# A change to a kernel

A Trainium2 kernel in raw Bass. Each change is traced through the code before it is run; then its result is given, and at the end why.

## The inputs

From the reference program:

~~~python
D_MODEL = 1024
BATCH = 1
SEQ = 512
DEPTH = 1
LRU_WIDTH = 512
LRU_BLOCKS = 8
LRU_BD = LRU_WIDTH // LRU_BLOCKS
LRU_C = 8.0
CONV_W = 4
DIFF_HEADS = 4
DIFF_HD = 64
DIFF_QBLK = 128
SWA_HEADS = 8
SWA_KV_HEADS = 2
SWA_GROUP = SWA_HEADS // SWA_KV_HEADS
SWA_HD = 64
WINDOW = 128
SWA_BLK = WINDOW
N_BRANCHES = 3
BRANCH_WIDTH = 512
REL_BUCKETS = 32
REL_MAX_DIST = 128
N_ATTN_HEADS = DIFF_HEADS + SWA_HEADS
N_EXPERTS = 32
TOP_K = 4
D_FF = 1024
SWIGLU_LIMIT = 7.0
SWIGLU_ALPHA = 1.702
MOE_BLK = 128
NORM_EPS = 1e-6
NEG_INF = -1e30
IN_SPLITS = (LRU_WIDTH, LRU_WIDTH,
             DIFF_HEADS * 2 * DIFF_HD, DIFF_HEADS * 2 * DIFF_HD, DIFF_HEADS * 2 * DIFF_HD,
             SWA_HEADS * SWA_HD, SWA_KV_HEADS * SWA_HD, SWA_KV_HEADS * SWA_HD,
             N_BRANCHES * D_MODEL)
IN_WIDTH = sum(IN_SPLITS)
DN_HEADS = 8
DN_HEAD_DIM = 64
DN_WIDTH = DN_HEADS * DN_HEAD_DIM
DN_CONV = 3
DN_CHUNK = 64
ATT_GROUPS = ((128, 1), (512, 4), (2048, 16))
N_GROUPS = 3
def setup_inputs(seed=0):
    out = dict(first_inputs(seed))
    for name, value in second_inputs(seed + 1).items():
        if name != "x":
            out[name + "_2"] = value
    return out
def setup_inputs(seed=0):
    import zlib
    import numpy as np
    out = dict(_drawn_inputs(seed))
    spreads = {}
    factors = {'norm_mix': 5.698,
     'norm_ffn': 2.866,
     'conv_b': 3.281,
     'lru_ba': 8.0,
     'lru_bx': 8.0,
     'diff_qnorm': 8.0,
     'diff_knorm': 8.0,
     'diff_lambda': 4.247,
     'diff_subln': 38.121,
     'swa_qnorm': 8.0,
     'swa_knorm': 8.0,
     'swa_sinks': 200.0,
     'b_router': 14.574,
     'b1': 8.0,
     'b2': 42.304,
     'dn_out_norm_w_2': 21.092,
     'attn_q_norm_w_2': 23.759,
     'attn_k_norm_w_2': 22.407,
     'norm2_w_2': 6.488}
    for name, (base, spread) in spreads.items():
        noise = np.random.default_rng([zlib.crc32(name.encode()), seed]).standard_normal(out[name].shape)
        drawn = base * np.exp(spread * noise) if base else spread * noise
        out[name] = jnp.asarray(drawn.astype(out[name].dtype))
    for name, factor in factors.items():
        out[name] = (out[name] * factor).astype(out[name].dtype)
    return out
~~~

## The kernel

This version passes the check below. Parts that the changes do not touch are left out, as marked.

~~~python
from contextlib import ExitStack, contextmanager
import math
import numpy as np
import concourse.bass as bass
from concourse import mybir
F32 = mybir.dt.float32
U32 = mybir.dt.uint32
I32 = mybir.dt.int32
F32R = mybir.dt.float32r
BF16 = mybir.dt.bfloat16
ACT = mybir.ActivationFunctionType
ALU = mybir.AluOpType
AX = mybir.AxisListType
P = 128
T = 512
TT = T // P
D = 1024
DK = D // P
# ... lines 19 to 97 left out
def pack_columns(i):
    def col(a):
        return np.asarray(a).reshape(-1, P).T
# ... lines 101 to 120 left out
    for name, (_, n) in COLS.items():
# ... lines 122 to 140 left out
class WeightRing:
    def __init__(self, nc, ctx):
        self.nc = nc
        self.buf, self.part = twin(nc, ctx, "weight_ring", [P, 12, UNIT_F])
        self.loaded = [ctx.enter_context(nc.semaphore(f"weights_loaded{s}")) for s in range(8)]
        self.used = ctx.enter_context(nc.semaphore("weights_used"))
        self.rounded = ctx.enter_context(nc.semaphore("weights_rounded"))
        self.split = ctx.enter_context(nc.semaphore("weights_split"))
# ... lines 149 to 151 left out
        self.done = {"act": 0, "dve": 0}
# ... lines 153 to 155 left out
    def restart(self, at):
        self.base = self.issued = self.taken = self.done["act"] = self.done["dve"] = at
# ... lines 158 to 168 left out
    def view(self, where, slot, dims):
        return where[:, slot, 0:dims[0] * dims[1]].rearrange("p (a b) -> p a b", a=dims[0])
    def slot(self, t):
        return (t - self.base) % self.slots
    def hi_slot(self, t):
        return self.slots + (t - self.base) % (self.slots // 2)
    def landed(self, t):
        return 16 * sum(len(self.units[u][0]) if isinstance(self.units[u][0], list) else 1
                        for u in range(self.base, t + 1) if self.slot(u) == self.slot(t))
    def load(self, sp, n):
        for _ in range(n):
# ... lines 180 to 183 left out
            s = self.slot(t)
            if t - self.base >= self.slots:
                sp.wait_ge(self.used, t - self.base - self.slots + 1)
            view = self.view(self.buf, s, dims)
            if isinstance(source, list):
                w = dims[1] // len(source)
                for g, part in enumerate(source):
                    sp.dma_start(view[:, :, w * g:w * g + w], part).then_inc(self.loaded[s], 16)
            else:
                sp.dma_start(view, source).then_inc(self.loaded[s], 16)
            self.issued += 1
    def landed_before(self, sp):
        sp.nop().then_inc(self.loaded[self.slot(self.issued)], 16)
        self.issued += 1
    def settle(self, sp):
        for t in range(max(self.base, self.issued - self.slots), self.issued):
            sp.wait_ge(self.loaded[self.slot(t)], self.landed(t))
    def ahead(self, who, eng, upto):
        end = len(self.units) if self.limit is None else self.limit
        while self.done[who] <= upto and self.done[who] < end:
            t = self.done[who]
            n = self.size(t)
            full, lo = self.buf[:, self.slot(t), 0:n], self.part[:, self.slot(t), 0:n]
            hi = self.part[:, self.hi_slot(t), 0:n]
            if who == "act":
                eng.wait_ge(self.loaded[self.slot(t)], self.landed(t))
                if t - self.base >= self.slots // 2:
                    eng.wait_ge(self.used, t - self.base - self.slots // 2 + 1)
                self.nc.scalar.activation(hi, full, ACT.Copy).then_inc(self.rounded, 1)
            else:
                eng.wait_ge(self.rounded, t - self.base + 1)
                self.nc.vector.tensor_tensor(lo, full, hi, ALU.subtract).then_inc(self.split, 1)
            self.done[who] += 1
    def take(self, pe):
        t = self.taken
        self.taken += 1
        pe.wait_ge(self.split, t - self.base + 1)
        dims = self.units[t][1]
        return self.view(self.part, self.hi_slot(t), dims), self.view(self.part, self.slot(t), dims)
def cols_of(w, k, c0, n=P):
    return w[0][:, k, c0:c0 + n], w[1][:, k, c0:c0 + n]
def build(nc, a, out):
    ctx = ExitStack()
    with ctx:
        dma_ok = ctx.enter_context(nc.allow_non_contiguous_dma(reason="weight tiles are strided"))
        ring = WeightRing(nc, ctx)
        def sb(stack, name, shape, dt=F32):
            return stack.enter_context(nc.sbuf_tensor(name, shape, dt))
        x_tok, x_part = twin(nc, ctx, "x_tok", [P, TT, D])
        xn_tok, xn_part = twin(nc, ctx, "xn_tok", [P, TT, D])
# ... lines 234 to 236 left out
        small = sb(ctx, "small", [P, 64])
        ps = ctx.enter_context(nc.psum_tensor("ps", [P, 8, 512], F32))
        K = {}
# ... lines 240 to 243 left out
        ident, head_sum, ones = K["ident"], K["head_sum"], K["ones"]
        def col(name, j=0, n=1):
            base, _ = COLS[name]
            return cols[:, base + j:base + j + n]
        @contextmanager
        def stage(*names):
            with ExitStack() as s:
                sems = [s.enter_context(nc.semaphore(n)) for n in names]
                with nc.Block() as block:
                    yield [block] + sems
                nums = [x.num for x in sems]
                nc.all_engine_barrier(sems_to_clear=range(min(nums), max(nums) + 1))
# ... lines 256 to 260 left out
        ring.slots = 4
# ... lines 262 to 269 left out
        ring.add_pair(wide(w_in, 2560), DK, 512, by_rows=False)
# ... lines 271 to 311 left out
        mod_cols = sb(first_block, "mod_cols", [P, 48])
        gate_rows = sb(first_block, "gate_rows", [P, 2, D])
        def reset_ring():
            nums = [s.num for s in ring.loaded + [ring.used, ring.rounded, ring.split]]
            nc.all_engine_barrier(sems_to_clear=range(min(nums), max(nums) + 1))
        mixer = ctx.enter_context(ExitStack())
        hT_hi = sb(mixer, "hT_hi", [P, DK, T], F32R)
        a_scale, gains, minus_lam = small[:, 16:20], small[:, 32:34], small[:, 34:35]
        cond = sb(mixer, "cond", [P, DK])
# ... lines 321 to 345 stand in the diff
                act.wait_ge(small_loaded, 16)
                act.wait_ge(lam_abs, 1)
                nc.scalar.activation(small[:, 20:24], small[:, 20:24], ACT.Exp, scale=-1.0).then_inc(lam_exp, 1)
                act.wait_ge(lam_sums, 1)
                nc.scalar.activation(small[:, 36:38], small[:, 36:38], ACT.Exp).then_inc(lam_exps, 1)
                act.wait_ge(lam_exp, 1)
                nc.scalar.activation(small[:, 20:24], small[:, 20:24], ACT.Ln, bias=col("one")).then_inc(lam_ln, 1)
                for t in range(TT):
                    act.wait_ge(x_loaded[t], 16)
                    nc.scalar.activation(hT_hi[:, 2 * t:2 * t + 2, :].rearrange("p k n -> p (k n)"), x_tok[:, t, :], ACT.Square,
# ... lines 356 to 370 stand in the diff
                for c in range(1, DK):
                    dve.wait_ge(tile_loaded[c], 16)
                    dve.drain()
                    if c < DK - 1:
# ... lines 375 to 383 stand in the diff
                                                       ALU.mult, ALU.max).then_inc(lam_abs, 1)
                        nc.vector.tensor_scalar(key_gain[:, :], col("attn_qnorm"), HD ** -0.5, col("attn_knorm"), ALU.mult, ALU.mult)
                        nc.vector.tensor_scalar(gains[:, 0:1], col("diff_qnorm"), HD ** -0.5, col("diff_knorm"), ALU.mult, ALU.mult)
                        nc.vector.tensor_scalar(gains[:, 1:2], col("swa_qnorm"), HD ** -0.5, col("swa_knorm"), ALU.mult, ALU.mult)
                        lv = [col("diff_lambda", HD * j, HD) for j in range(4)]
                        nc.vector.tensor_tensor(lam_prod[:, 0, :], lv[0], lv[1], ALU.mult)
                        nc.vector.tensor_tensor(lam_prod[:, 1, :], lv[2], lv[3], ALU.mult)
                        dve.drain()
                        nc.vector.tensor_reduce(small[:, 36:38], lam_prod, AX.X, ALU.add).then_inc(lam_sums, 1)
                    if c == 5:
                        dve.wait_ge(lam_exps, 1)
                        nc.vector.tensor_tensor(minus_lam, small[:, 37:38], small[:, 36:37], ALU.subtract)
                        dve.drain()
                        nc.vector.tensor_scalar(minus_lam, minus_lam, -LAMBDA_INIT, None, ALU.add)
                        dve.wait_ge(lam_ln, 1)
                        nc.vector.tensor_scalar(small[:, 24:28], col("lru_lambda", 0, BC), -1.0, 0.0, ALU.mult, ALU.max)
                        dve.drain()
# ... lines 401 to 415 stand in the diff
            bank = lambda k: ps[:, banks[k % len(banks)], :]
            def root(act, halves):
                if halves:
                    act.wait_ge(summed, 1)
                nc.scalar.activation(small[:, 12:16], small[:, 8:12], ACT.Sqrt, scale=1.0 / D, bias=col("eps")).then_inc(rooted, 1)
            def factors(dve, halves):
                if halves:
                    nc.vector.tensor_tensor(small[:, 8:12], small[:, 0:4], small[:, 4:8], ALU.add).then_inc(summed, 1)
                dve.wait_ge(rooted, 1)
                nc.vector.reciprocal(small[:, 8:12], small[:, 12:16])
                dve.drain()
            def rows(dve):
                for t in range(TT):
                    nc.vector.tensor_scalar(xn_tok[:, t, :], x_tok[:, t, :], small[:, 8 + t:9 + t], None, ALU.mult).then_inc(rows_ready, 1)
            def turn(pe, k):
                if k == 0:
                    pe.wait_ge(rows_ready, TT)
                if k >= len(banks):
                    pe.wait_ge(lo_ready, k - len(banks) + 1)
                for t in range(TT):
                    last = nc.tensor.transpose(bank(k)[:, P * t:P * t + P], xn_tok[:, t, P * k:P * k + P], ident)
                last.then_inc(turned, 1)
            def to_hi(act, k):
                if shift is None:
                    act.wait_ge(turned, k + 1)
                    nc.scalar.activation(hi[:, k, :], bank(k), ACT.Identity, scale=scale(k), bias=0.0).then_inc(hi_ready, 1)
# ... lines 442 to 444 left out
                else:
                    act.wait_ge(turned, k + 1)
                    nc.scalar.activation(full[:, k, :], bank(k), ACT.Identity, scale=scale(k), bias=shift(k)).then_inc(full_ready, 1)
                    act.wait_ge(full_ready, k // 2 + 1)
                    nc.scalar.activation(hi[:, k, :], full[:, k, :], ACT.Copy).then_inc(hi_ready, 1)
            def to_lo(dve, k):
                if shift is None:
                    dve.wait_ge(hi_ready, k + 1)
                    nc.vector.scalar_tensor_tensor(lo[:, k, :], bank(k), scale(k), hi[:, k, :], ALU.mult, ALU.subtract).then_inc(lo_ready, 1)
                    return
                if k % 2:
                    dve.wait_ge(turned, k + 1)
                    nc.vector.tensor_scalar(full[:, k, :], bank(k), scale(k), shift(k), ALU.mult, ALU.add).then_inc(odd_ready, 1)
                dve.wait_ge(hi_ready, k + 1)
                nc.vector.tensor_tensor(lo[:, k, :], full[:, k, :], hi[:, k, :], ALU.subtract).then_inc(lo_ready, 1)
            return root, factors, rows, turn, to_hi, to_lo
        in_ring = lambda x: x[:, 6:8, :].rearrange("p s n -> p (s n)").rearrange("p (k t) -> p k t", k=DK)
        hT_full, hT_lo = in_ring(ring.buf), in_ring(ring.part)
# ... lines 463 to 465 left out
        x_flat = x_tok[:, :, :].rearrange("p t d -> p (t d)")
        xn_flat = xn_tok[:, :, :].rearrange("p t d -> p (t d)")
        def chan(buf, at_, n=BC, w=T):
            return buf[:, at_:at_ + n * w].rearrange("p (c t) -> p c t", c=n)
# ... lines 470 to 477 left out
        bias_rows = nc.dram_tensor("bias_rows", (N_BIAS_HEADS, TOEP), F32)
        bias_room = ring.buf[:, 8:12, :].rearrange("p s n -> p (s n)")
        shift_d = bias_room[:, 0:2048].rearrange("p (h x) -> p h x", h=4)
        shift_s = bias_room[:, 2048:4096].rearrange("p (h x) -> p h x", h=8)
        onehot, mask = bias_room[0:BUCKETS, 4096:4096 + TOEP], bias_room[0:N_BIAS_HEADS, 4736:4736 + TOEP]
        rel_bias, rows = bias_room[0:BUCKETS, 5376:5376 + N_BIAS_HEADS], bias_room[0:N_BIAS_HEADS, 5504:5504 + TOEP]
        half = TOEP // 2
# ... lines 485 to 501 stand in the diff
                ring.load(sp, 2)
                sp.wait_ge(bias_summed, 1)
                sp.dma_start(bias_rows.ap(), rows).then_inc(bias_stored, 16)
                sp.wait_ge(bias_stored, 16)
                src = bass.AP(tensor=bias_rows.ap().tensor, offset=0, ap=[[1, P], [TOEP, 4], [1, 512]])
                sp.dma_start(shift_d, src).then_inc(shifted, 16)
                src = bass.AP(tensor=bias_rows.ap().tensor, offset=4 * TOEP + 256, ap=[[1, P], [TOEP, 8], [1, 256]])
                sp.dma_start(shift_s, src).then_inc(shifted, 16)
                ring.load(sp, 4)
                sp.wait_ge(lru_loaded, 32)
            @block.tensor
            def _(pe):
                w = None
                def prod(n):
                    nonlocal w
                    if n % 2 == 0:
                        w = ring.take(pe)
                    if n >= 4:
                        pe.wait_ge(raw_ready, n - 3)
# ... lines 521 to 523 left out
                    last.then_inc(group_ready, 1)
                    if n == 7:
                        pe.wait_ge(group_ready, n + 1)
                        nc.tensor.nop().then_inc(ring.used, 1)
                def gates(c):
                    if c == 0:
                        pe.wait_ge(lru_loaded, 32)
                    pe.wait_ge(conv_ready, c + 1)
                    if c >= 2:
                        pe.wait_ge(gates_done, 2 * c - 2)
                    at = 4 + 2 * (c % 2)
                    nc.tensor.matmul(ps[:, at, :], lru_w[:, 0, c, :], xc[:, c, :], start=True, stop=True)
                    nc.tensor.matmul(ps[:, at + 1, :], lru_w[:, 1, c, :], xc[:, c, :], start=True, stop=True).then_inc(gates_ready, 1)
                def bias_sums():
                    pe.wait_ge(bias_loaded, 48)
# ... lines 539 to 541 left out
                    last.then_inc(bias_ready, 1)
                def flip(j):
                    if j == 0:
                        pe.wait_ge(shifted, 32)
                    if j < 4:
                        pe.wait_ge(gates_done, 6 if j < 2 else 8)
                    else:
                        pe.wait_ge(flip_copied, j - 3)
                    src = shift_d[:, j, :] if j < 4 else shift_s[:, 2 * j - 8:2 * j - 6, :]
# ... lines 551 to 567 stand in the diff
                pe.wait_ge(bias_summed, 1)
                for c in range(BC):
                    gates(c)
                    prod(3 + c)
                prod(7)
                for j in range(8):
                    flip(j)
            @block.scalar
            def _(act):
                def flip_out(j):
                    act.wait_ge(flipped, j + 1)
                    if j < 4:
                        nc.scalar.activation(diff_bias[:, j, :], ps[:, 4 + j, :], ACT.Copy).then_inc(flip_copied, 1)
                    else:
                        nc.scalar.activation(swa_bias[:, 2 * j - 8:2 * j - 6, :], ps[:, j, :].rearrange("p (h x) -> p h x", h=2), ACT.Copy)
                def raw(c):
                    ring.ahead("act", act, first_unit + c // 2 + 1)
                    act.wait_ge(group_ready, c + 1)
# ... lines 586 to 593 stand in the diff
                ring.ahead("act", act, first_unit + 3)
                for c in range(BC):
                    if c == 3:
                        ring.ahead("act", act, first_unit + 4)
                    at = 4 + 2 * (c % 2)
                    act.wait_ge(gates_ready, c + 1)
                    nc.scalar.activation(r_gate[:, c, :], ps[:, at, :], ACT.Sigmoid, bias=col("lru_ba", c)).then_inc(gates_done, 1)
                    nc.scalar.activation(i_gate[:, c, :], ps[:, at + 1, :], ACT.Sigmoid, bias=col("lru_bx", c)).then_inc(gates_done, 1)
                act.wait_ge(gates_done, 2 * BC)
                for c in range(BC):
                    nc.scalar.activation(a_dec[:, c, :], r_gate[:, c, :], ACT.Exp, scale=a_scale[:, c:c + 1]).then_inc(decay_ready, 1)
                for c in range(BC):
                    nc.scalar.activation(mult_[:, c, :], r_gate[:, c, :], ACT.Tanh, scale=a_scale[:, c:c + 1]).then_inc(tanh_ready, 1)
                for c in range(BC):
                    act.wait_ge(square_ready, c + 1)
                    nc.scalar.activation(mult_[:, c, :], mult_[:, c, :], ACT.Sqrt, scale=-1.0).then_inc(mult_ready, 1)
                for c in range(BC):
                    act.wait_ge(group_ready, 5 + c)
                    nc.scalar.activation(gelu[:, c, :], ps[:, c, :], ACT.Gelu_apprx_tanh).then_inc(gelu_ready, 1)
                for j in range(8):
# ... lines 614 to 622 stand in the diff
                for c in range(BC):
                    if c == 1:
                        dve.wait_ge(bias_ready, 1)
                        for j in range(2):
                            nc.vector.tensor_tensor(rows[:, half * j:half * j + half], ps[0:N_BIAS_HEADS, 4 + j, 0:half],
                                                    mask[:, half * j:half * j + half], ALU.add)
                        dve.drain().then_inc(bias_summed, 1)
                    ring.ahead("dve", dve, first_unit + c // 2 + 1)
                    taps = [col("conv_w", 4 * c + k) for k in range(4)]
                    dve.wait_ge(raw_ready, c + 1)
                    nc.vector.tensor_scalar(xc[:, c, :], xp[:, c, 0:T], taps[0], col("conv_b", c), ALU.mult, ALU.add)
# ... lines 634 to 637 left out
                    last.then_inc(conv_ready, 1)
                ring.ahead("dve", dve, first_unit + 3)
                for c in range(BC):
                    if c == 3:
                        ring.ahead("dve", dve, first_unit + 4)
                    dve.wait_ge(gates_done, 2 * c + 2)
                    nc.vector.tensor_tensor(xc[:, c, :], xc[:, c, :], i_gate[:, c, :], ALU.mult)
                dve.drain()
                for c in range(BC):
                    dve.wait_ge(decay_ready, c + 1)
                    nc.vector.tensor_tensor(i_gate[:, c, :], a_dec[:, c, :], a_dec[:, c, :], ALU.mult)
                dve.drain()
                for c in range(BC):
                    dve.wait_ge(tanh_ready, c + 1)
                    nc.vector.scalar_tensor_tensor(mult_[:, c, :], i_gate[:, c, :], 1.0, mult_[:, c, :], ALU.add, ALU.mult)\
                        .then_inc(square_ready, 1)
                for c in range(BC):
                    dve.wait_ge(mult_ready, c + 1)
# ... lines 656 to 659 left out
                for c in range(BC):
                    dve.wait_ge(gelu_ready, c + 1)
                    nc.vector.tensor_tensor(oT[:, 0, c, :], oT[:, 0, c, :], gelu[:, c, :], ALU.mult)
        def attention(units, stats, s_buf, p_turned):
# ... lines 664 to 670 left out
            with stage("scores_ready", "scores_read", "maxima_ready", "exps_ready", "probs_ready", "turned", "turned_read",
# ... lines 672 to 706 left out
                def _(act):
                    for i in range(N + 2):
# ... lines 709 to 714 left out
                        if i < N:
# ... lines 716 to 721 left out
                            for j in range(n):
                                s = s_buf[:, i % 3, pitch * j:pitch * j + w]
                                last = nc.scalar.activation(s, s, ACT.Exp, bias=stats[:, 0, at_[i] + j:at_[i] + j + 1],
# ... lines 725 to 727 left out
                def _(dve):
# ... lines 729 to 737 left out
                    for i in range(N + 3):
                        if i < N:
# ... lines 740 to 746 left out
                            nc.vector.tensor_tensor(s, seg_view(s_bank[i % 2], u), u["bias"], ALU.add).then_inc(scores_read, 1)
# ... lines 748 to 759 left out
                        if 1 <= i <= N:
# ... lines 761 to 771 left out
                            nc.vector.reciprocal(recip, sums)
# ... lines 773 to 784 left out
        def lay_out(elements, batches, units, subs=(), after=(), room_after=None, out_after=None, gate_after=None, lse=False, mods=0):
# ... lines 786 to 796 left out
            for u in range(n_units + 1):
                job(("round", u), "act", 2.0, 3, ("round", u - 1) if u else None, ("prod", last_in[u - 2] + 1, 0) if u >= 2 else None)
                job(("split", u), "dve", 2.4, 3, ("round", u), ("split", u - 1) if u else None)
# ... lines 800 to 929 left out
        def stream(hT, elements, batches, units, order, sq, factors, v_turn, stats, s_buf, p_turned, sub=None, merge=None, side=None, lse_of=None, mods=None):
            N = len(units)
            first_unit = ring.taken
# ... lines 933 to 952 left out
            with stage("group_ready", "bank_free0", "bank_free1", "squared", "summed", "rooted", "factors_ready", "spread_ready",
# ... lines 954 to 995 left out
                if mods is not None:
                    @block.gpsimd
                    def _(pool):
                        for g, at in enumerate(mods["from"]):
                            if g:
                                pool.wait_ge(mod_added, DK * g)
                            if mods["after"][g]:
                                pool.wait_ge(mod_summed, mods["after"][g])
                            nc.gpsimd.memset(mods["sum"][g], 0.0)
                            pool.drain()
                            pool.dma_start(mods["sum"][g][0:1, :], a["b_ada"][0:1, at:at + 512]).then_inc(mod_started, 16)
                            for c in range(DK):
                                n = DK * g + c
                                if c and (mod_rooms[n] == mod_rooms[n - 1]):
                                    pool.wait_ge(mod_added, n)
                                elif c >= 2:
                                    pool.wait_ge(mod_added, n - 1)
                                pool.dma_start(mod_room(n), w_ada[P * c:P * c + P, at:at + 512]).then_inc(mod_loaded[mod_rooms[n]], 16)
                @block.tensor
                def _(pe):
# ... lines 1016 to 1021 left out
                    def prod(e, k):
# ... lines 1023 to 1033 left out
                        if k == steps - 1:
                            last.then_inc(group_ready, 1)
                            if e == len(elements) - 1:
                                pe.wait_ge(group_ready, e + 1)
# ... lines 1038 to 1122 left out
                    def mod_total(g):
# ... lines 1124 to 1130 left out
                        last.then_inc(mod_summed, 1)
# ... lines 1132 to 1157 left out
                def _(act):
# ... lines 1159 to 1163 left out
                    def square(e):
                        b, _ = batch_of[e]
                        act.wait_ge(group_ready, e + 1)
# ... lines 1167 to 1171 left out
                    def out(e):
                        x = elements[e]
                        bank = bank_of(e)
                        act.wait_ge(group_ready, e + 1)
# ... lines 1176 to 1179 left out
                        elif x["kind"] == "k":
                            nc.scalar.activation(room_of(e, x["dst"]), bank, ACT.Identity, scale=x["gain"], bias=0.0).then_inc(bank_free[e % 2], 1)
# ... lines 1182 to 1185 left out
                        elif x["kind"] == "branch":
# ... lines 1187 to 1191 left out
                            nc.scalar.activation(merge["branch"][:, branch_at[e] % 4, :], bank, ACT.Copy, scale=0.5).then_inc(bank_free[e % 2], 1)
                        else:
# ... lines 1194 to 1200 left out
                            nc.scalar.activation(gate_room(e), bank, ACT.Tanh, scale=0.5).then_inc(bank_free[e % 2], 1)
# ... lines 1202 to 1207 left out
                    def square_root(b):
# ... lines 1209 to 1212 left out
                        nc.scalar.activation(root(b)[:, 0:m], ps[:, 2, 0:m], ACT.Sqrt, scale=1.0 / HD, bias=col("eps")).then_inc(rooted, 1)
# ... lines 1214 to 1218 left out
                    def sub_square_root(h):
# ... lines 1220 to 1222 left out
                        nc.scalar.activation(sub["root"][:, 0:TT], ps[:, 2, 0:TT], ACT.Sqrt, scale=1.0 / P, bias=col("eps")).then_inc(rooted, 1)
# ... lines 1224 to 1274 left out
                    def mod_read(g):
                        act.wait_ge(mod_summed, g + 1)
# ... lines 1277 to 1314 left out
                def _(dve):
                    sinks_seen = [0]
                    def sums(b):
                        m = 8 * len(batches[b]["elements"])
                        dve.wait_ge(rooted, sums_before["sum", b] + 1)
# ... lines 1320 to 1335 left out
                    def sub_sums(h):
                        dve.wait_ge(rooted, sums_before["sub_sums", h] + 1)
# ... lines 1338 to 1592 left out
        def merge_branches(hT, sources, mergedT, sig, gated):
            NB = len(sources)
            first_unit = ring.taken
# ... lines 1596 to 1598 left out
                def _(sp):
                    ring.load(sp, 6 * NB)
# ... lines 1601 to 1626 left out
                def _(act):
                    def round_source(n):
                        full, hi, _ = sources[n]
                        nc.scalar.activation(hi, full, ACT.Copy).then_inc(source_rounded, 1)
                    round_source(0)
                    for p in range(2 * NB):
                        ring.ahead("act", act, first_unit + 3 * p + 1)
                        if p % 2 == 0 and p // 2 + 1 < NB:
                            round_source(p // 2 + 1)
                        for m in range(4):
                            i = 4 * p + m
                            ring.ahead("act", act, first_unit + 3 * p + 2 + m // 2)
                            act.wait_ge(gate_ready, i + 1)
                            if i >= 2:
                                act.wait_ge(merged, i - 1)
                            nc.scalar.activation(sig[:, i % 2, :], ps[:, m, :], ACT.Sigmoid).then_inc(sig_ready, 1)
# ... lines 1643 to 1663 left out
        def project_out(srcT, gate, load_x=None, more=()):
            full, hi, lo = srcT
            first_unit = ring.taken
# ... lines 1667 to 1669 left out
                def _(sp):
                    if load_x is not None:
                        sp.dma_start(x_tok[:, :, :], load_x.rearrange("(t p) d -> p t d", p=P)).then_inc(x_loaded, 16)
                    for dst, src in more:
                        sp.dma_start(dst, src).then_inc(more_loaded, 16)
                    ring.load(sp, 4)
                    if more:
                        sp.wait_ge(more_loaded, 16 * len(more))
# ... lines 1678 to 1696 left out
                def _(act):
                    for k in range(DK):
                        nc.scalar.activation(hi[:, k, :], full[:, k, :], ACT.Copy).then_inc(rounded, 1)
                    for j in range(2):
                        ring.ahead("act", act, first_unit + 2 * j + 2)
                        for t in range(TT):
                            act.wait_ge(x_ready, 4 * j + t + 1)
                            nc.scalar.activation(ring.buf[:, 11 - 4 * j, 512 * t:512 * t + 512], x_tok[:, t, 512 * j:512 * j + 512], ACT.Square,
                                                 accum_out=small[:, 4 * j + t:4 * j + t + 1])
# ... lines 1706 to 1778 left out
        def route(norm_sems, tables_loaded, first_rounded, hf_even, hf_odd, h_turned, h_ready, h_stored, turned_logits, logits_copied,
# ... lines 1780 to 1786 left out
            def on_sync(sp, load_ahead):
                sp.dma_start(w_router[:, :, :], a["w_router"][0].rearrange("(k p) e -> p k e", p=P)).then_inc(tables_loaded, 16)
                sp.dma_start(b2_sb[:, :], a["b2"][0]).then_inc(tables_loaded, 16)
                load_ahead(sp)
                for t in range(TT):
                    sp.wait_ge(h_ready, t + 1)
                    sp.dma_start(h_rows[P * t:P * t + P, :], h_out[:, t, :]).then_inc(h_stored, 16)
                ring.settle(sp)
                sp.wait_ge(h_stored, 16 * TT)
# ... lines 1796 to 1798 left out
            def on_tensor(pe):
# ... lines 1800 to 1830 left out
                nc.tensor.matmul(ps[:, 1, 0:E * TT + E], K["before"], chosen[:, :, :].rearrange("p t e -> p (t e)"), start=True, stop=False)
# ... lines 1832 to 1844 left out
            def on_scalar(act, clear_bias):
# ... lines 1846 to 1852 left out
                for k in range(0, DK, 2):
                    act.wait_ge(norm_turned, k + 1)
                    nc.scalar.activation(hfT[:, k, :], ps[:, k % 4, :], ACT.Identity, scale=mod_cols[:, 32 + k:33 + k],
                                         bias=mod_cols[:, 24 + k:25 + k]).then_inc(hf_even, 1)
# ... lines 1857 to 1882 left out
            def on_vector(dve):
# ... lines 1884 to 1972 left out
        def experts_pass(rounds, prefetched, sems, joined, routed=None):
# ... lines 1974 to 2036 left out
            def load_tile(sp, t, o, src, dims):
                rows = dims[0] // 2
                for part in range(2):
                    q, slot, half, _ = t.half(o + part)
# ... lines 2041 to 2047 left out
            def on_sync(sp):
# ... lines 2049 to 2052 left out
                def prologue(t):
# ... lines 2054 to 2057 left out
                    if prefetched:
                        for o in range(4):
                            _, slot, half, _ = t.half(o)
# ... lines 2061 to 2118 left out
            def on_tensor(pe):
# ... lines 2120 to 2199 left out
            def on_scalar(act):
# ... lines 2201 to 2213 left out
                def read_out(t):
                    buf = 1 - t.parity
# ... lines 2216 to 2263 left out
            def on_vector(dve):
# ... lines 2265 to 2396 left out
            def _(pool):
                of_router[1](pool)
                of_pass[1](pool)
                of_rounds[1](pool)
            @block.tensor
            def _(pe):
                of_router[2](pe)
                of_pass[2](pe)
                of_rounds[2](pe)
            @block.scalar
            def _(act):
                of_router[3](act, of_pass[5])
                of_pass[3](act)
                of_rounds[3](act)
                for t in range(TT):
                    act.wait_ge(x_ready, t + 1)
                    nc.scalar.activation(junk[:, t, :], x_tok[:, t, :], ACT.Square, accum_out=small[:, 8 + t:9 + t])
# ... lines 2414 to 2449 left out
        ring.limit = None
# ... lines 2451 to 2485 left out
        first_unit = ring.taken
        x_mid = nc.dram_tensor("x_mid", (T, D), F32).ap()
        with stage(*NORM, "x_stored", "ab_loaded", "w_ab_rounded", "w_ab_ready", "abT_ready", "abT_read", "ab_ready", "ab_biased", "ab_exp", "g_ready", "cum_ready",
# ... lines 2489 to 2495 left out
            norm_root, norm_factors, norm_rows, norm_turn, norm_to_hi, norm_to_lo = norm_steps(
                norm_sems, (2, 3, 4, 5), lambda k: col("norm1", k), None, None, *h1T)
            @block.sync
            def _(sp):
                for _ in range(2):
                    ring.landed_before(sp)
                sp.dma_start(x_mid.rearrange("(t p) d -> p t d", p=P), x_tok[:, :, :]).then_inc(x_stored, 16)
                sp.dma_start(w_ab, w_in2[:, 2048:2080].rearrange("(k p) n -> p k n", p=P)).then_inc(ab_loaded, 16)
                sp.dma_start(masks[:, :, :], a["joins"].rearrange("p (m i) -> p m i", i=HD)).then_inc(ab_loaded, 16)
                ring.load(sp, 8)
                sp.wait_ge(ab_loaded, 32)
                sp.wait_ge(x_stored, 16)
# ... lines 2508 to 3035 left out
        first_unit = ring.taken
# ... lines 3037 to 3039 left out
            def _(sp):
                ring.load(sp, 2)
            @block.tensor
            def _(pe):
                for n, t in enumerate(tiles_in_order):
                    pe.wait_ge(rows_ready, n + 1)
                    for c in range(BC):
                        last = nc.tensor.transpose(ps[:, 4 + n, P * c:P * c + P], v_tok[:, t, P * c:P * c + P], ident)
                    last.then_inc(turned, 1)
            @block.scalar
            def _(act):
                for pair in tile_pairs:
                    nc.scalar.activation(v_tok[:, pair, :], dn_out[:, pair, :], ACT.Square).then_inc(squared, 1)
                act.wait_ge(sums_ready, 1)
                nc.scalar.activation(roots, sums, ACT.Sqrt, scale=1.0 / HD, bias=col("eps")).then_inc(rooted, 1)
                ring.ahead("act", act, first_unit)
                for n, t in enumerate(tiles_in_order):
                    act.wait_ge(turned, n + 1)
                    act.wait_ge(rows_ready, TT)
                    nc.scalar.activation(dn_out[:, :, P * t:P * t + P], ps[:, 4 + n, :].rearrange("p (c n) -> p c n", c=BC), ACT.Copy)
# ... lines 3060 to 3157 left out
        with stage(*NORM, "pads_ready", "up_ready", "raw_ready", "convolved", "gates_ready", "hidden_ready") as (
                block, *norm_sems, pads_ready, up_ready, raw_ready, convolved, gates_ready, hidden_ready):
            norm_lo = norm_sems[-1]
            norm_root, norm_factors, norm_rows, norm_turn, norm_to_hi, norm_to_lo = norm_steps(
                norm_sems, (4, 5, 6, 7), lambda k: col("norm2", k), None, None, *h1T)
            @block.sync
            def _(sp):
                ring.load(sp, FFC)
# ... lines 3166 to 3243 left out
            def _(pe):
                for j in range(ND):
                    w = ring.take(pe)
                    pe.wait_ge(hid_split, j + 1)
                    for t in range(TT):
                        for h in range(2):
                            for k in range(2):
                                tok = slice(P * t, P * t + P)
                                last = product(nc, ps[:, 2 * t + h, :], (hid_hi2[:, j % 4, k, tok], actT_lo[:, 2 * j + k, tok]),
                                               cols_of(w, k, 512 * h, 512), j == 0 and k == 0, j == ND - 1 and k == 1)
                        if j == ND - 1:
                            last.then_inc(down_ready, 1)
                    if j < ND - 1:
                        last.then_inc(ring.used, 1)
            @block.scalar
            def _(act):
                for j in range(ND):
                    if j >= 4:
                        act.wait_ge(ring.used, first_down - ring.base + j - 3)
                    nc.scalar.activation(hid_hi2[:, j % 4], actT[:, 2 * j:2 * j + 2, :], ACT.Copy).then_inc(hid_rounded, 1)
                    ring.ahead("act", act, first_down + j + 1)
            @block.vector
            def _(dve):
                for j in range(ND):
                    dve.wait_ge(hid_rounded, j + 1)
                    nc.vector.tensor_tensor(actT_lo[:, 2 * j:2 * j + 2, :], actT[:, 2 * j:2 * j + 2, :], hid_hi2[:, j % 4], ALU.subtract)\
                        .then_inc(hid_split, 1)
                    ring.ahead("dve", dve, first_down + j + 1)
                for t in range(TT):
                    dve.wait_ge(down_ready, t + 1)
                    nc.vector.tensor_tensor(x_tok[:, t, :], x_tok[:, t, :], ps[:, 2 * t:2 * t + 2, :].rearrange("p b n -> p (b n)"),
                                            ALU.add).then_inc(rows_ready, 1)
            @block.sync
            def _(sp):
                ring.load(sp, ND)
                for t in range(TT):
                    sp.wait_ge(rows_ready, t + 1)
                    sp.dma_start(out[0, P * t:P * t + P, :], x_tok[:, t, :]).then_inc(stored, 16)
                sp.wait_ge(stored, 16 * TT)
# ... lines 3283 to 3316 left out
~~~

## The check

Each version is built for the chip and then run in the instruction-level simulator with its race detector on. The run must end, and the outputs must be finite and agree with the reference within bounds. A version can fail by a data race, a semaphore race, a deadlock, NaN or inf, wrong values, a read of memory that it has not written, or a refusal by the build. The simulator fills memory that was never written with NaN and refuses most reads of bytes that still belong to an earlier tile.

## Change 1, to the kernel above

~~~diff
--- before.py
+++ after.py
@@ -321,25 +321,27 @@
         c_raw = ring.buf[:, 0, 0:DK]
         lam_prod = xn_tok[:, 3, 0:2 * HD].rearrange("p (a b) -> p a b", a=2)
         mod_sum = gate_rows[:, :, :].rearrange("p a d -> p (a d)")
-        with stage("c_loaded", "small_loaded", "const_loaded", *[f"x_loaded{t}" for t in range(TT)], *[f"tile_loaded{c}" for c in range(DK)],
-                   "cond_ready", "mod_summed", "picked", "lam_abs", "lam_exp", "lam_ln", "lam_sums", "lam_exps", "rooted") as (
-                block, c_loaded, small_loaded, const_loaded, x_loaded0, x_loaded1, x_loaded2, x_loaded3,
-                *tile_loaded, cond_ready, mod_summed, picked, lam_abs, lam_exp, lam_ln, lam_sums, lam_exps, rooted):
+        start_sems = ["c_loaded", "small_loaded", "const_loaded", *[f"x_loaded{t}" for t in range(TT)], *[f"tile_loaded{c}" for c in range(DK)],
+                      "cond_ready", "mod_summed", "picked", "mods_ready", "lam_abs", "lam_exp", "lam_ln", "lam_sums", "lam_exps", "rooted", "inverted"]
+        def startup(rows_ready, c_loaded, small_loaded, const_loaded, x_loaded0, x_loaded1, x_loaded2, x_loaded3,
+                    tile_loaded0, tile_loaded1, tile_loaded2, tile_loaded3, tile_loaded4, tile_loaded5, tile_loaded6, tile_loaded7,
+                    cond_ready, mod_summed, picked, mods_ready, lam_abs, lam_exp, lam_ln, lam_sums, lam_exps, rooted, inverted):
             x_loaded = (x_loaded0, x_loaded1, x_loaded2, x_loaded3)
-            @block.sync
-            def _(sp):
+            tile_loaded = (tile_loaded0, tile_loaded1, tile_loaded2, tile_loaded3, tile_loaded4, tile_loaded5, tile_loaded6, tile_loaded7)
+            halves_of = lambda x, h: x.rearrange("p (a n) -> p a n", a=2)[:, :, 512 * h:512 * h + 512]
+            chunks_of = lambda x, h: x.rearrange("p (a k) -> p a k", a=2)[:, :, 4 * h:4 * h + 4]
+            def on_sync(sp):
                 sp.dma_start(c_raw, a["columns"][:, 0:DK]).then_inc(c_loaded, 16)
                 for c in range(DK):
                     sp.dma_start(ring.buf[:, 4 + c, :], w_ada[P * c:P * c + P, 0:2048]).then_inc(tile_loaded[c], 16)
                     if c == 1:
                         sp.dma_start(cols[:, :], a["columns"]).then_inc(small_loaded, 16)
-                for t in range(TT):
-                    sp.dma_start(x_tok[:, t, :], a["x"][0, P * t:P * t + P, :]).then_inc(x_loaded[t], 16)
+                        for t in range(TT):
+                            sp.dma_start(x_tok[:, t, :], a["x"][0, P * t:P * t + P, :]).then_inc(x_loaded[t], 16)
                 sp.wait_ge(c_loaded, 16)
                 sp.wait_ge(cond_ready, 1)
                 ring.load(sp, 2)
-            @block.scalar
-            def _(act):
+            def on_scalar(act):
                 act.dma_start(const[:, :], a["const"]).then_inc(const_loaded, 16)
                 act.wait_ge(c_loaded, 16)
                 nc.scalar.activation(cond[:, :], c_raw, ACT.Silu).then_inc(cond_ready, 1)
@@ -356,15 +358,17 @@
                                          accum_out=small[:, t:t + 1])
                 act.drain()
                 nc.scalar.activation(small[:, 4:8], small[:, 0:4], ACT.Sqrt, scale=1.0 / D, bias=col("eps")).then_inc(rooted, 1)
-            @block.tensor
-            def _(pe):
-                pe.wait_ge(const_loaded, 16)
-                for b in range(16):
-                    pe.wait_ge(mod_summed, b // 8 + 1)
-                    last = nc.tensor.matmul(ps[:, 0, b:b + 1], mod_sum[:, P * b:P * b + P], ones[:, 0:1], start=True, stop=True)
-                last.then_inc(picked, 1)
-            @block.vector
-            def _(dve):
+                act.wait_ge(inverted, 1)
+                for t in range(TT):
+                    nc.scalar.activation(xn_tok[:, t, :], x_tok[:, t, :], ACT.Identity, scale=small[:, 8 + t:9 + t], bias=0.0).then_inc(rows_ready, 1)
+                act.wait_ge(mod_summed, 2)
+            def on_tensor(pe):
+                for h in range(2):
+                    pe.wait_ge(mod_summed, h + 1)
+                    for b in (*range(4 * h, 4 * h + 4), *range(8 + 4 * h, 12 + 4 * h)):
+                        last = nc.tensor.matmul(ps[:, 2 + h, b:b + 1], mod_sum[:, P * b:P * b + P], ones[:, 0:1], start=True, stop=True)
+                    last.then_inc(picked, 1)
+            def on_vector(dve):
                 dve.wait_ge(cond_ready, 1)
                 dve.wait_ge(tile_loaded[0], 16)
                 nc.vector.tensor_scalar(mod_sum, ring.buf[:, 4, :], cond[:, 0:1], None, ALU.mult)
@@ -375,9 +379,12 @@
                         nc.vector.scalar_tensor_tensor(mod_sum, ring.buf[:, 4 + c, :], cond[:, c:c + 1], mod_sum, ALU.mult, ALU.add)
                     else:
                         for h in range(2):
-                            part = slice(1024 * h, 1024 * h + 1024)
-                            nc.vector.scalar_tensor_tensor(mod_sum[:, part], ring.buf[:, 4 + c, part], cond[:, c:c + 1], mod_sum[:, part],
-                                                           ALU.mult, ALU.add).then_inc(mod_summed, 1)
+                            nc.vector.scalar_tensor_tensor(halves_of(mod_sum, h), halves_of(ring.buf[:, 4 + c, :], h), cond[:, c:c + 1],
+                                                           halves_of(mod_sum, h), ALU.mult, ALU.add).then_inc(mod_summed, 1)
+                    if c == 4:
+                        dve.wait_ge(rooted, 1)
+                        nc.vector.reciprocal(small[:, 8:12], small[:, 4:8])
+                        dve.drain().then_inc(inverted, 1)
                     if c == 2:
                         dve.wait_ge(small_loaded, 16)
                         nc.vector.scalar_tensor_tensor(small[:, 20:24], col("lru_lambda", 0, BC), -1.0, col("lru_lambda", 0, BC),
@@ -401,15 +408,14 @@
                         nc.vector.tensor_tensor(small[:, 24:28], small[:, 24:28], small[:, 20:24], ALU.add)
                         dve.drain()
                         nc.vector.tensor_scalar(a_scale, small[:, 24:28], -8.0, None, ALU.mult)
-                dve.wait_ge(picked, 1)
-                nc.vector.tensor_tensor(mod_cols[:, 0:16], ps[:, 0, 0:16], col("b_ada", 0, 16), ALU.add)
+            def columns(dve, h):
+                dve.wait_ge(picked, h + 1)
+                nc.vector.tensor_tensor(chunks_of(mod_cols[:, 0:16], h), chunks_of(ps[:, 2 + h, 0:16], h), chunks_of(col("b_ada", 0, 16), h), ALU.add)
                 dve.drain()
-                nc.vector.scalar_tensor_tensor(mod_cols[:, 8:16], mod_cols[:, 8:16], 1.0, col("norm_mix", 0, 8), ALU.add, ALU.mult)
-                dve.wait_ge(rooted, 1)
-                nc.vector.reciprocal(small[:, 8:12], small[:, 4:8])
-                dve.drain()
-                for t in range(TT):
-                    nc.vector.tensor_scalar(xn_tok[:, t, :], x_tok[:, t, :], small[:, 8 + t:9 + t], None, ALU.mult)
+                nc.vector.scalar_tensor_tensor(mod_cols[:, 8 + 4 * h:12 + 4 * h], mod_cols[:, 8 + 4 * h:12 + 4 * h], 1.0, col("norm_mix", 4 * h, 4),
+                                               ALU.add, ALU.mult)
+                dve.drain().then_inc(mods_ready, 1)
+            return on_sync, on_scalar, on_tensor, on_vector, columns, const_loaded, mod_summed, mods_ready
         NORM = ["norm_summed", "norm_rooted", "norm_rows", "norm_turned", "norm_full", "norm_odd", "norm_hi", "norm_lo"]
         def norm_steps(sems, banks, scale, shift, full, hi, lo):
             summed, rooted, rows_ready, turned, full_ready, odd_ready, hi_ready, lo_ready = sems
@@ -485,17 +491,26 @@
         first_unit = ring.taken
         with stage(*NORM, "lru_loaded", "group_ready", "raw_ready", "conv_ready", "gates_ready", "gates_done", "decay_ready",
                    "tanh_ready", "square_ready", "mult_ready", "gelu_ready",
-                   "xp_ready", "bias_loaded", "bias_ready", "bias_summed", "bias_stored", "shifted", "flipped", "flip_copied") as (
-                block, *norm_sems, lru_loaded, group_ready, raw_ready, conv_ready, gates_ready, gates_done, decay_ready,
-                tanh_ready, square_ready, mult_ready, gelu_ready,
-                xp_ready, bias_loaded, bias_ready, bias_summed, bias_stored, shifted, flipped, flip_copied):
+                   "xp_ready", "bias_loaded", "bias_ready", "bias_summed", "bias_stored", "shifted", "flipped", "flip_copied", "half_split",
+                   *start_sems) as (
+                block, *sems):
+            norm_sems = sems[0:len(NORM)]
+            (lru_loaded, group_ready, raw_ready, conv_ready, gates_ready, gates_done, decay_ready, tanh_ready, square_ready, mult_ready, gelu_ready,
+             xp_ready, bias_loaded, bias_ready, bias_summed, bias_stored, shifted, flipped, flip_copied, half_split) = sems[len(NORM):-len(start_sems)]
+            start_sync, start_scalar, start_tensor, start_vector, start_columns, const_loaded, mod_summed, mods_ready = startup(
+                norm_sems[2], *sems[-len(start_sems):])
             norm_lo = norm_sems[-1]
+            first_lo = ring.view(ring.part, ring.slot(first_unit), (DK, 256))
+            first_full = ring.view(ring.buf, ring.slot(first_unit), (DK, 256))
+            first_hi = ring.view(ring.part, ring.hi_slot(first_unit), (DK, 256))
             _, _, _, norm_turn, norm_to_hi, norm_to_lo = norm_steps(
                 norm_sems, (4, 5, 6, 7), lambda k: mod_cols[:, 8 + k:9 + k], lambda k: mod_cols[:, k:k + 1], hT_full, *hT)
             @block.sync
             def _(sp):
+                start_sync(sp)
                 sp.dma_start(lru_w[:, 0], a["lru_a"].rearrange("p (c j) -> p c j", c=BC)).then_inc(lru_loaded, 16)
                 sp.dma_start(lru_w[:, 1], a["lru_x"].rearrange("p (c j) -> p c j", c=BC)).then_inc(lru_loaded, 16)
+                sp.wait_ge(mod_summed, 2)
                 sp.dma_start(onehot, a["bucket_onehot"]).then_inc(bias_loaded, 16)
                 sp.dma_start(mask, a["bucket_mask"]).then_inc(bias_loaded, 16)
                 sp.dma_start(rel_bias, a["rel_bias"]).then_inc(bias_loaded, 16)
@@ -551,17 +566,22 @@
                     nc.tensor.matmul(ps[:, 4 + j % 4, :], K["flip"], src, start=True, stop=True).then_inc(flipped, 1)
                 def first_two():
                     nonlocal w
-                    norm_turn(pe, 0)
-                    norm_turn(pe, 1)
-                    w = ring.take(pe)
+                    for k in range(4):
+                        norm_turn(pe, k)
+                    start_tensor(pe)
+                    pe.wait_ge(half_split, 1)
+                    w = first_hi, first_lo
                     for k in range(DK):
-                        if k + 2 < DK:
-                            norm_turn(pe, k + 2)
+                        if 4 <= k + 3 < DK:
+                            norm_turn(pe, k + 3)
+                        if k == 4:
+                            w = ring.take(pe)
                         pe.wait_ge(norm_lo, k + 1)
                         for n in range(2):
                             last = product(nc, ps[:, n, :], cols_of(w, k, P * n), (hT[0][:, k, :], hT[1][:, k, :]), k == 0, k == DK - 1)
                             if k == DK - 1:
                                 last.then_inc(group_ready, 1)
+                pe.wait_ge(const_loaded, 16)
                 first_two()
                 bias_sums()
                 prod(2)
@@ -586,8 +606,11 @@
                     if c == 0:
                         act.wait_ge(xp_ready, 1)
                     nc.scalar.activation(xp[:, c, 3:3 + T], ps[:, c % 4, :], ACT.Copy).then_inc(raw_ready, 1)
+                start_scalar(act)
                 ring.ahead("act", act, first_unit)
                 for k in range(DK):
+                    if k % 4 == 0:
+                        act.wait_ge(mods_ready, k // 4 + 1)
                     norm_to_hi(act, k)
                 for c in range(BC):
                     raw(c)
@@ -614,9 +637,16 @@
                     flip_out(j)
             @block.vector
             def _(dve):
-                nc.vector.engine_nop().then_inc(norm_sems[2], TT)
-                ring.ahead("dve", dve, first_unit)
-                for k in range(DK):
+                start_vector(dve)
+                start_columns(dve, 0)
+                dve.wait_ge(ring.rounded, 1)
+                nc.vector.tensor_tensor(first_lo[:, 0:4, :], first_full[:, 0:4, :], first_hi[:, 0:4, :], ALU.subtract).then_inc(half_split, 1)
+                norm_to_lo(dve, 0)
+                start_columns(dve, 1)
+                norm_to_lo(dve, 1)
+                nc.vector.tensor_tensor(first_lo[:, 4:8, :], first_full[:, 4:8, :], first_hi[:, 4:8, :], ALU.subtract).then_inc(ring.split, 1)
+                ring.done["dve"] += 1
+                for k in range(2, DK):
                     norm_to_lo(dve, k)
                 nc.vector.memset(xp[:, :, 0:3], 0.0)
                 dve.drain().then_inc(xp_ready, 1)
~~~

### Trace

1. The diff in order.
   - (a) The stage holding `block, c_loaded, ...` becomes a function `startup` over `start_sems`, adding `mods_ready` and `inverted`. The x loads move inside `if c == 1`.
   - (b) `on_scalar` gains the four xn_tok rows and a wait on `mod_summed` 2. `on_tensor` works in halves, in banks 2 and 3.
   - (c) The last tile `c == 7` is split by `halves_of`. The reciprocal moves to `c == 4`.
   - (d) `columns(dve, h)` writes mod_cols half by half.
   - (e) The mixer stage takes all semaphores plus `half_split`, defines `first_lo/full/hi`, and sync waits `mod_summed` 2 before the bias loads.
   - (f) `first_two` turns four tiles first and takes the unit at k == 4.
   - (g) Scalar waits `mods_ready` at k = 0 and 4.
   - (h) Vector splits the first unit in two parts.

2. Unpacking. `start_sems` has 3 + 4 + 8 + 4 + 7 = 26 names. `startup` takes `rows_ready` and then 3 + 4 + 8 + 4 + 7 = 26 parameters in the same order. The middle tuple has 20 names against 20 stage names, and NORM has 8, so `sems` holds 54. With the ring's 8 + 3 this is below the 256 on the core, of which some are reserved.

3. The removed barrier: which bytes did it protect? The ada tiles lie in ring.buf slots 4..11. `ring.part` is used in place over `ring.buf` (lo at the same slot as full), so the twin is treated as one memory. Slot 4 is the hi slot of unit 0, slots 6 and 7 are hT_full/hT_lo, and slots 8..11 are bias_room.
   - Scalar's write of slot 4 follows `act.wait_ge(mod_summed, 2)`. The second increment sits on the last tile read, and each read of an earlier tile is followed by `dve.drain()`. Ordered.
   - Scalar's write of hT_full also follows that wait.
   - The `onehot`, `mask` and `rel_bias` loads follow `sp.wait_ge(mod_summed, 2)`.
   - Units 0 and 1 go to slots 0 and 1. c_raw in slot 0 is read before `cond_ready`, which sync awaits. Units 2 and 3 go to slots 2 and 3, untouched by startup.

4. lru_w is loaded before the `mod_summed` wait. Does it overlap x_tok, now still live? Its declaration is among lines left out, so the printed lines do not decide it. It cannot share xn_tok safely even before the change, since the old stage also loaded it while the turns read xn_tok. No fault is shown.

5. xn_tok and the statistics. `lam_prod` is xn_tok[:, 3, 0:128], written and reduced at c == 2. Scalar writes row 3 only after `inverted`, raised by a drain at c == 4, so the reduction is over. The reciprocal waits `rooted`, which scalar raises after `lam_abs` and `lam_sums` from c == 2 and after the x loads. No wait there needs anything beyond c == 2, so no cycle. `small[:, 8:12]` reaches scalar through `dve.drain().then_inc(inverted, 1)`. Four rows give `rows_ready` 4, and `turn` waits TT = 4 once at k == 0. The removed `engine_nop` carried exactly this count.

6. Halves against matmul columns. mod_sum has 2048 columns, viewed as 2 x 1024. h = 0 covers 0..511 and 1024..1535, which are b = 0..3 and 8..11. h = 1 covers 512..1023 and 1536..2047, b = 4..7 and 12..15. The loop in `on_tensor` names the same b. While the tensor engine reads half 0, the vector engine may write half 1, but the bytes are disjoint. In-place reads of mod_sum at c == 7 follow the drain at the loop's head.

7. PSUM banks. `picked` 1 rides on the last matmul into bank 2, and the TensorE page of the Trainium skill states that matmuls complete in program order. Vector then reads bank 2 while bank 3 is filled: different banks, so no collision of the kind the PSUM page describes. `columns(1)` reads bank 3 after `picked` 2 while products write banks 0 and 1. Turns use 4..7. `prod(2)`, presumably into bank 2 as `raw` reads `c % 4`, comes after `norm_lo` 8, later than both column reads on vector. `chunks_of` reads only columns 4h..4h+3 and 8+4h..11+4h, all written.

8. mod_cols. For h = 0 columns 0..3 and 8..11 are formed, with drains after each step, then `mods_ready` 1. Scalar's k = 0 and 2 read shift k and scale 8 + k: inside. At k = 4 it waits 2. Vector's `norm_to_lo(1)` uses 1 and 9, ready. `col("b_ada")` and `norm_mix` follow vector's `small_loaded` wait at c == 2.

9. Split of the first unit. Scalar rounds unit 0 and raises `rounded` to 1, which vector awaits. The first subtraction covers k 0..3 and raises `half_split`; the second covers 4..7 and raises `split` to 1. The tensor engine uses `first_hi, first_lo` for k 0..3 after `half_split`, then `ring.take` at k == 4 waits `split` 1. `ring.done["dve"] += 1` keeps later `ahead` calls at unit 1, and `taken` advances once, so `prod(2)` takes unit 1. Counts agree.

10. Turns and cycles. k = 0..3 are turned up front into banks 4..7 without a wait on lo. Then loop k = 1 turns 4 (lo_ready 1), k = 2 turns 5 (2), k = 4 turns 7 (4), and k = 5 gives 8, excluded. Each value has been awaited as `norm_lo` in the previous trip.
    Does vector stall? It waits `picked` 1 (tensor after turns 0..3 and `mod_summed` 1), `rounded` 1 (scalar after `mod_summed` 2), hi_ready 1 (scalar after `mods_ready` 1), `picked` 2, then turned 2 and hi_ready 2. All come from engines not awaiting a later vector step. `norm_to_lo(4)` needs turned 5, issued at loop k = 1, which needs only `half_split` and lo 1. `turn(7)` precedes the take, and `split` is raised before `norm_to_lo(2)`. No cycle.

11. Consumers that lost the barrier. Const: the only printed users are on tensor, behind `pe.wait_ge(const_loaded, 16)`. a_scale, read by scalar much later, follows vector's later drained increments. hT_hi scratch is written by scalar and rewritten by scalar, with `act.drain()` and the `inverted` wait between. `xp` memset follows lo 8, hence all turns and row reads.

12. Weighing. Every printed access found has an ordering line. The riskiest new access is scalar's rounding into slot 4 over ada tile 0, closed by `act.wait_ge(mod_summed, 2)`. The residue is the unseen place of lru_w. The forecast is a pass.

Verdict before the run: it passes the check (chance of passing: 80 in 100).

### Result

The version passed the check. It also gave the right result on a Trainium2 chip.

## Why change 1 passed

A near version failed with a data race:

~~~text
PsumBankConflict: PSUM bank conflict (core 0): DVE READ(ps) and the earlier PE WRITE(ps) both use PSUM bank 3, partitions 0-31, and nothing orders them: the earlier instruction is PE instruction #32 and engine DVE is only synchronized with PE instructions through #24.
Prior Instruction I-134 :  PE Matmult out=[dt.float32@ps_set+1551:[[4096, 128], [1, 1]]] in=[dt.float32@const_set+384:[[1154, 128], [1, 1]], dt.float32@gate_rows_set+1920:[[2048, 128], [1, 128]]] start_tensor_calc=True stop_tensor_calc=True tile_size=(128, 128) tile_position=(0, 0)  update:S[picked]++1
[cut]
~~~

From that version to this one:

~~~diff
--- before.py
+++ after.py
@@ -367,5 +367,5 @@
                     pe.wait_ge(mod_summed, h + 1)
                     for b in (*range(4 * h, 4 * h + 4), *range(8 + 4 * h, 12 + 4 * h)):
-                        last = nc.tensor.matmul(ps[:, 3, b:b + 1], mod_sum[:, P * b:P * b + P], ones[:, 0:1], start=True, stop=True)
+                        last = nc.tensor.matmul(ps[:, 2 + h, b:b + 1], mod_sum[:, P * b:P * b + P], ones[:, 0:1], start=True, stop=True)
                     last.then_inc(picked, 1)
             def on_vector(dve):
@@ -411,5 +411,5 @@
             def columns(dve, h):
                 dve.wait_ge(picked, h + 1)
-                nc.vector.tensor_tensor(chunks_of(mod_cols[:, 0:16], h), chunks_of(ps[:, 3, 0:16], h), chunks_of(col("b_ada", 0, 16), h), ALU.add)
+                nc.vector.tensor_tensor(chunks_of(mod_cols[:, 0:16], h), chunks_of(ps[:, 2 + h, 0:16], h), chunks_of(col("b_ada", 0, 16), h), ALU.add)
                 dve.drain()
                 nc.vector.scalar_tensor_tensor(mod_cols[:, 8 + 4 * h:12 + 4 * h], mod_cols[:, 8 + 4 * h:12 + 4 * h], 1.0, col("norm_mix", 4 * h, 4),
~~~

It could most easily have broken where the column read is split in two. Vector reads half 0 after `dve.wait_ge(picked, h + 1)` with h = 0, while the tensor engine may already be running the eight matmuls of half 1. The line that keeps them apart is `ps[:, 2 + h, b:b + 1]`, matched by `ps[:, 2 + h, 0:16]` in `columns`: half 0 uses bank 2 and half 1 uses bank 3.

The near version differs only in those two lines and puts both halves in bank 3. Its message names the write at `ps_set+1551`. Since 1551 = 3·512 + 15, and `gate_rows_set+1920` = 128·15, it is b = 15, the last matmul of half 1. DVE is synchronized only through PE #24, eight before #32, and half 1 has eight matmuls, so the read is very likely `columns(dve, 0)`. The columns are disjoint; the shared bank is the fault.

The rule comes from the message, and the Trainium skill's PSUM page agrees: engines must be kept apart by bank and quadrant, not by address. The kernel before the change used one bank, 0, safely, because its single read waited for `picked`, raised after all 16 matmuls.

The trace in hindsight. Step 7 decided it: "Vector then reads bank 2 while bank 3 is filled: different banks". That is the pair the near version breaks. Step 12 named the rounding into slot 4 as riskiest; that access is ordered too, though no failing run of it is printed.

Step 4 rested on the left-out place of `lru_w`, step 3 on an assumed twin in one memory, and step 7 on "presumably into bank 2" for `prod(2)`. The pass shows that no fault came of these in the simulator's checks, and the right chip result agrees; neither shows what the left-out lines say.

To carry over. When one PSUM result is split so that an engine reads the first part while the tensor engine writes the rest, check that the parts lie in different banks (or quadrants); disjoint columns of one bank are not enough.
